# Hybrid layer: gated convolution, retention and biased attention with final RMSNorm

A Trainium2 kernel in Tile, and a series of changes to it. Each change is traced through the code, then its result is given.

The kernel splits every fp32 weight unit into a `hi` and a `lo` part, on `nc.scalar` and then `nc.vector` or `nc.gpsimd`, and multiplies those of `wi` on `nc.tensor` with the split input `xh` and `xl`. A first loop over eight chunks fills the `pa` and `pv` accumulators, and the loop over `STEPS` then computes the remaining projections. The `mid` and `then` tables hang the convolution, retention and attention stages on chosen steps. Their results go through `put_y` into `yh` and `yl`, which `out_part` multiplies with `wo` before the final normalisation and the stores. Pools with a fixed number of slots per tag (`ps` six, `acc` two, `pt` three, `st` four) hold the tiles; recorded data dependencies and slot releases order the engines.

## The inputs

The reference program's inputs, by name, type and shape:

~~~text
x: float32 [1, 256, 1024]
norm_g: float32 [1, 1024]
w_in: float32 [1, 1024, 3840]
conv_w: float32 [1, 31, 256]
conv_b: float32 [1, 256]
conv_ln_g: float32 [1, 256]
conv_ln_b: float32 [1, 256]
conv_pw_w: float32 [1, 256, 256]
conv_pw_b: float32 [1, 256]
w_out: float32 [1, 1024, 1024]
final_g: float32 [1024]
~~~

## The kernel

This version passes the check below.

~~~python
from contextlib import ExitStack
import numpy as np
import concourse.bass as bass
import concourse.tile as tile
from concourse import mybir
from concourse.masks import make_identity
from concourse._compat import with_exitstack
F32 = mybir.dt.float32
BF16 = mybir.dt.bfloat16
F32R = mybir.dt.float32r
AF = mybir.ActivationFunctionType
ALU = mybir.AluOpType
PSUM = bass.MemoryType.PSUM
P = 128
SEQ = 256
D = 1024
KC = D // P
HD = 64
TAPS = 31
RET_HEADS = 4
ATT_HEADS = 8
GW = 512
WARM = 7
RAW, PARTS = 7, 8
SPLIT_AHEAD, LOAD_AHEAD = 4, 6
ON_DVE = set(range(10))
A_VAL, A_GLU, A_GATE, R_Q, R_K, R_V, R_GATE, M_Q, M_K, M_V, M_GATE = (
    0, 256, 512, 768, 1024, 1280, 1536, 1792, 2304, 2816, 3328)
FIRST = [(A_VAL, P), (A_GLU, P), (A_VAL + P, P), (A_GLU + P, P), (R_V, 256), (R_GATE, 256)]
STEPS = ["rq0", "rk0", "rq1", "rk1", "ag0", "ag1"] + [f"mv{i}" for i in range(4)] + \
    [f"mg{i}" for i in range(4)] + ["mq0", "pw"] + [f"{a}{i}" for i in range(4) for a in ("mq", "mk")][1:]
SLOT = {"rq": R_Q, "rk": R_K, "ag": A_GATE, "mg": M_GATE, "mq": M_Q, "mk": M_K}
ROW = {"mv": M_V}
CH = 32
FILL = {"rq0": 4, "rk0": 5, "rq1": 4, "rk1": 4, "ag0": 4, "ag1": 5, "mv0": 5, "mv1": 5, "mv2": 5, "mv3": 5, "mg0": 5,
        "mg1": 5, "mg2": 6}
@with_exitstack
def hybrid(ctx: ExitStack, tc: tile.TileContext, xt, xn, wi, wo, taps, pw, fg, dec, bias, out):
    nc = tc.nc
    const = ctx.enter_context(tc.tile_pool(name="const", bufs=1))
    rawp = ctx.enter_context(tc.tile_pool(name="rawp", bufs=RAW))
    hlp = ctx.enter_context(tc.tile_pool(name="hlp", bufs=PARTS))
    work = ctx.enter_context(tc.tile_pool(name="work", bufs=2))
    psum = ctx.enter_context(tc.tile_pool(name="psum", bufs=6, space=PSUM))
    accp = ctx.enter_context(tc.tile_pool(name="accp", bufs=2, space=PSUM))
    ctx.enter_context(tc.manual_schedule())
    def bank(name):
        return psum.tile([P, 512], F32, name=name, tag="ps")
    def side(name):
        return accp.tile([P, 512], F32, name=name, tag="acc")
    w_of = lambda n: nc.const_aps.tensor(1.0, [P, n], BF16)
    p_warm = side("p_warm")
    for _ in range(WARM):
        nc.tensor.matmul(p_warm, w_of(P), w_of(512), start=True, stop=True)
    tiny = const.tile([P, 2], F32, name="tiny")
    nc.gpsimd.memset(tiny, 0.0)
    nc.scalar.activation(tiny[:, 1:2], tiny[:, 0:1], AF.Sigmoid)
    mhalf = const.tile([P, 8], F32, name="mhalf")
    nc.gpsimd.memset(mhalf, -0.5)
    ident = const.tile([P, P], F32, name="ident")
    make_identity(nc, ident)
    u = const.tile([P, 2, TAPS - 1 + SEQ], F32, name="u")
    nc.gpsimd.memset(u[:, :, :TAPS - 1], 0.0)
    units = []
    CUTS = [(0, 256, 1024)] + [(0, 1024)] * (KC - 1)
    for k in range(KC):
        for a, b in zip(CUTS[k], CUTS[k][1:]):
            units.append((wi, k * 2 * GW + a, b - a, f"g{k}_{a}"))
    ROWS = len(units)
    at_step, off = {}, KC * 2 * GW
    for name in STEPS:
        at_step[name] = len(units)
        if name == "pw":
            units.append((pw, 0, 512, name))
        else:
            units.append((wi, off, 2 * GW, name))
            off += 2 * GW
    WO = len(units)
    units += [(wo, h * KC * GW + 2 * i * GW, 2 * GW, f"o{h}_{i}") for i in range(4) for h in range(2)]
    raws, parts = {}, {}
    def load(j):
        src, off, n, name = units[j]
        raws[j] = rawp.tile([P, 1024], F32, name="raw_" + name, tag="raw")[:, :n]
        nc.sync.dma_start(out=raws[j], in_=src[:, off:off + n])
    def high(j):
        n, name = units[j][2:]
        hi = hlp.tile([P, 1024], F32R, name="hi_" + name, tag="hi")[:, :n]
        lo = hlp.tile([P, 1024], F32R, name="lo_" + name, tag="lo")[:, :n]
        nc.scalar.copy(out=hi, in_=raws[j])
        parts[j] = hi, lo
    def low(j):
        hi, lo = parts[j]
        eng = nc.vector if j in ON_DVE else nc.gpsimd
        eng.tensor_tensor(out=lo, in0=raws.pop(j), in1=hi.bitcast(F32), op=ALU.subtract)
    at = {"load": 0, "split": 0}
    def ahead(j):
        while at["load"] < min(len(units), j + LOAD_AHEAD + 1) or at["split"] < min(len(units), j + SPLIT_AHEAD + 1):
            if at["split"] < min(at["load"], j + SPLIT_AHEAD + 1) and at["load"] - at["split"] >= RAW - 1 or \
                    at["load"] >= min(len(units), j + LOAD_AHEAD + 1):
                high(at["split"])
                low(at["split"])
                at["split"] += 1
            else:
                load(at["load"])
                extra.get(at["load"], lambda: None)()
                at["load"] += 1
    xt_sb = const.tile([P, CH + KC * SEQ], F32, name="xt_sb", tag="xt_dec")
    xh = const.tile([P, KC, SEQ], F32R, name="xh")
    xl = const.tile([P, KC, SEQ], F32R, name="xl")
    xn_sb = const.tile([P, 2, D], F32, name="xn_sb")
    ch = const.tile([P, CH], F32, name="ch")
    cb = [ch[:, 8 + c:9 + c] for c in range(2)]
    lng = [ch[:, 10 + c:11 + c] for c in range(2)]
    lnb = [ch[:, 12 + c:13 + c] for c in range(2)]
    pwb = [ch[:, 14 + c:15 + c] for c in range(2)]
    tp = const.tile([P, 2, TAPS], F32, name="tp")
    dec_sb = const.tile([P, RET_HEADS, 384], F32, name="dec_sb", tag="xt_dec")
    bias_sb = {0: const.tile([P, 4, 384], F32, name="bias0")}
    fg_sb = const.tile([P, D], F32, name="fg_sb")
    def load_x(k0, k1):
        a, b = (0 if k0 == 0 else CH + k0 * SEQ), CH + k1 * SEQ
        nc.sync.dma_start(out=xt_sb[:, a:b], in_=xt[:, a:b])
    def load_fg():
        nc.sync.dma_start(out=fg_sb, in_=bass.AP(tensor=fg.tensor, offset=fg.offset, ap=[[0, P], [1, D]]))
    def load_bias(i):
        if i:
            bias_sb[i] = const.tile([P, 4, 384], F32, name="bias1", tag="xt_dec")
        nc.sync.dma_start(out=bias_sb[i], in_=bias[:, 4 * i:4 * i + 4])
    extra = {ROWS + 1: lambda: nc.sync.dma_start(out=tp, in_=taps),
             ROWS + 3: lambda: nc.sync.dma_start(out=dec_sb, in_=dec),
             ROWS + 9: lambda: load_bias(0),
             ROWS + 13: lambda: load_bias(1),
             WO + 7: load_fg}
    def x_chunk(k):
        src, g = xt_sb[:, CH + k * SEQ:CH + (k + 1) * SEQ], xt_sb[:, k:k + 1]
        if k == 0:
            nc.vector.tensor_scalar(xh[:, k], src, g, None, op0=ALU.mult)
        else:
            nc.scalar.activation(xh[:, k], src, AF.Copy, scale=g)
        nc.vector.scalar_tensor_tensor(xl[:, k], src, g, xh[:, k].bitcast(F32), op0=ALU.mult, op1=ALU.subtract)
    def rsqrt(dst, src, n, mul, add):
        t = work.tile([P, 8], F32, name="rs_t", tag="rs_t")[:, :n]
        nc.vector.tensor_scalar(t, src, mul, add, op0=ALU.mult, op1=ALU.add)
        nc.gpsimd.tensor_tensor(out=dst, in0=t, in1=mhalf[:, :n], op=ALU.pow)
    ss = const.tile([P, 2], F32, name="ss")
    rstd = const.tile([P, 2], F32, name="rstd")
    rb_sb = const.tile([P, SEQ], F32, name="rb_sb")
    def square(b):
        junk = work.tile([P, D], BF16, name="junk", tag="junk", bufs=1)
        nc.scalar.activation(junk, xn_sb[:, b], AF.Square, accum_out=ss[:, b:b + 1])
    def mm3(p, lh, ll, rh, rl, first, last):
        nc.tensor.matmul(p, lh, rh, start=first, stop=False)
        nc.tensor.matmul(p, ll, rh, start=False, stop=False)
        return nc.tensor.matmul(p, lh, rl, start=False, stop=last)
    pa = [bank(f"p_a{i}")[:, :SEQ] for i in range(4)]
    pv = [bank("p_rv0"), side("p_rv1")]
    def first_block(k, pieces):
        for w, part in ((0, 0), (0, 1), (1, 0)):
            for a, hi, lo in pieces:
                wt, xs = lo if w else hi, xl if part else xh
                flags = dict(start=(k == 0 and w == 0 and part == 0), stop=(k == KC - 1 and w == 1))
                n = wt.shape[1]
                for c in range(a // P, min(4, (a + n) // P)):
                    nc.tensor.matmul(pa[c], wt[:, c * P - a:(c + 1) * P - a], xs[:, k], **flags)
                if a + n > GW:
                    for b in range(2):
                        nc.tensor.matmul(pv[b], xs[:, k, b * P:(b + 1) * P], wt[:, n - GW:], **flags)
    j = 0
    load_x(0, 1)
    for k in range(KC):
        mine = list(range(j, j + len(CUTS[k]) - 1))
        for m in mine:
            load(m)
        if k in (0, 2, 4):
            load_x(k + 1, KC if k == 4 else k + 3)
        if k in (4, 6):
            nc.sync.dma_start(out=xn_sb[:, k // 6], in_=xn[:, k // 6])
        if k:
            x_chunk(k)
        high(mine[0])
        if k == 0:
            x_chunk(k)
        low(mine[0])
        for m in mine[1:]:
            high(m)
            low(m)
        if k in (6, 7):
            square(k - 6)
        if k == 7:
            rsqrt(rstd, ss, 2, 1.0 / D, 1e-6)
        for m, a in zip(mine, CUTS[k]):
            first_block(k, [(a, *parts.pop(m))])
        j += len(mine)
    nc.vector.tensor_copy(out=ch, in_=xt_sb[:, :CH])
    at["load"] = at["split"] = ROWS
    ahead(ROWS - 1)
    rb = side("p_rb")
    for b in range(2):
        nc.tensor.matmul(rb[:, b * P:(b + 1) * P], rstd[:, b:b + 1].to_broadcast([P, P]), ident, start=True, stop=True)
    nc.scalar.copy(out=rb_sb, in_=rb[:, :SEQ])
    mv = const.tile([P, 2, 512], F32, name="mv")
    mgate = const.tile([P, 4, SEQ], F32, name="mgate")
    rv = const.tile([P, 2, 256], F32, name="rv")
    rgate = const.tile([P, 2, 256], F32, name="rgate")
    def slot(name, between):
        hi, lo = parts.pop(at_step[name])
        p = bank("p_" + name)[:, :SEQ]
        for k in range(KC):
            s = slice(k * P, (k + 1) * P)
            nc.tensor.matmul(p, hi[:, s], xh[:, k], start=(k == 0), stop=False)
            nc.tensor.matmul(p, hi[:, s], xl[:, k], start=False, stop=False)
        for f in between:
            f()
        for k in range(KC):
            s = slice(k * P, (k + 1) * P)
            nc.tensor.matmul(p, lo[:, s], xh[:, k], start=False, stop=(k == KC - 1))
        return p
    row_banks = {}
    def row(name, between):
        hi, lo = parts.pop(at_step[name])
        g, i = name[:2], int(name[2])
        if i == 0:
            row_banks[g] = [bank(f"p_{g}{b}") for b in range(2)]
        for w in range(2):
            if w:
                for f in between:
                    f()
            for k in (2 * i, 2 * i + 1):
                s = slice((k % 2) * GW, (k % 2 + 1) * GW)
                for part in range(2 - w):
                    for b in range(2):
                        nc.tensor.matmul(row_banks[g][b], (xl if part else xh)[:, k, b * P:(b + 1) * P],
                                         (lo if w else hi)[:, s], start=(k == 0 and w == 0 and part == 0),
                                         stop=(k == KC - 1 and w == 1))
        return row_banks[g]
    def scaled(dst, p):
        nc.vector.tensor_tensor(out=dst, in0=p, in1=rb_sb, op=ALU.mult)
    yh = const.tile([P, KC, SEQ], F32R, name="yh")
    yl = const.tile([P, KC, SEQ], F32R, name="yl")
    def put_y(c, src):
        nc.scalar.copy(out=yh[:, c], in_=src)
        nc.vector.tensor_tensor(out=yl[:, c], in0=src, in1=yh[:, c].bitcast(F32), op=ALU.subtract)
    agate = const.tile([P, 2, SEQ], F32, name="agate")
    sh = const.tile([P, 2, SEQ], F32R, name="sh")
    sll = const.tile([P, 2, SEQ], F32R, name="sll")
    acc = [const.tile([P, SEQ], F32, name=f"acc{c}") for c in range(2)]
    sums = [side(f"sums{c}")[:, :SEQ] for c in range(2)]
    todo = [(c, t) for t in range(TAPS) for c in range(2)]
    def glu(c, val, gl):
        sg = work.tile([P, SEQ], F32, name="sg", tag="sg", bufs=1)
        scaled(sg, gl)
        nc.scalar.activation(sg, sg, AF.Sigmoid)
        scaled(val, val)
        nc.vector.tensor_tensor(out=u[:, c, TAPS - 1:], in0=val, in1=sg, op=ALU.mult)
    def fill(n):
        for c, t in todo[:n]:
            w = tp[:, c, t:t + 1]
            if t == 0:
                nc.vector.tensor_scalar(sums[c], u[:, c, :SEQ], w, cb[c], op0=ALU.mult, op1=ALU.add)
            else:
                to = acc if t == TAPS - 1 else sums
                nc.vector.scalar_tensor_tensor(to[c], u[:, c, t:t + SEQ], w, sums[c],
                                               op0=ALU.mult, op1=ALU.add)
        del todo[:n]
    yn = const.tile([P, 2, 256], F32, name="yn")
    def conv_norm():
        for b in range(2):
            p = bank(f"p_ln{b}")
            for c in range(2):
                nc.tensor.transpose(p[:, c * P:(c + 1) * P], acc[c][:, b * P:(b + 1) * P], ident)
            s6 = work.tile([P, 6], F32, name="ln_s", tag="ln_s")
            mvv = work.tile([P, 2], F32, name="ln_mv", tag="ln_mv")
            rs = work.tile([P, 1], F32, name="ln_r", tag="ln_r")
            nc.vector.bn_stats(out=s6, in_=p[:, :256])
            nc.vector.bn_aggr(out=mvv, in_=s6)
            rsqrt(rs, mvv[:, 1:2], 1, 1.0, 1e-5)
            norms.append((b, p, mvv, rs))
    norms = []
    def conv_scale():
        for b, p, mvv, rs in norms:
            nc.vector.tensor_scalar(yn[:, b], p[:, :256], mvv[:, 0:1], rs, op0=ALU.subtract, op1=ALU.mult)
    def conv_back():
        for c in range(2):
            p = bank(f"p_z{c}")[:, :SEQ]
            for b in range(2):
                nc.tensor.transpose(p[:, b * P:(b + 1) * P], yn[:, b, c * P:(c + 1) * P], ident)
            nc.scalar.activation(sh[:, c], p, AF.Silu, bias=lnb[c], scale=lng[c])
            nc.scalar.activation(p, p, AF.Silu, bias=lnb[c], scale=lng[c])
            nc.vector.tensor_tensor(out=sll[:, c], in0=p, in1=sh[:, c].bitcast(F32), op=ALU.subtract)
    def conv_point():
        pwh, pwl = parts.pop(at_step["pw"])
        for c in range(2):
            p = bank(f"p_pw{c}")[:, :SEQ]
            for k in range(2):
                s = slice(k * 256 + c * P, k * 256 + (c + 1) * P)
                mm3(p, pwh[:, s], pwl[:, s], sh[:, k], sll[:, k], k == 0, k == 1)
            nc.vector.scalar_tensor_tensor(p, p, pwb[c], agate[:, c], op0=ALU.add, op1=ALU.mult)
            put_y(c, p)
    rq, rk, st = {}, {}, {}
    def heads(p, name):
        t = work.tile([P, SEQ], F32, name=name, tag=name)
        scaled(t, p)
        return t
    def ret_scores(c):
        ps = [bank(f"p_st{2 * c + a}") for a in range(2)]
        for lhs, rhs, o, n in ((slice(0, P), slice(0, SEQ), 0, 256), (slice(P, SEQ), slice(P, SEQ), 256, P)):
            for a in range(2):
                r = slice(HD * a, HD * (a + 1))
                nc.tensor.matmul(ps[a][:, o:o + n], rk[c][r, lhs], rq[c][r, rhs], start=True, stop=True)
        for a in range(2):
            h = 2 * c + a
            st[h] = work.tile([P, 384], F32, name=f"st{h}", tag="st", bufs=4)
            nc.vector.tensor_tensor(out=st[h], in0=ps[a][:, :384], in1=dec_sb[:, h], op=ALU.mult)
    yr = const.tile([P, 2, 256], F32, name="yr")
    rets = []
    def ret_values():
        for b in range(2):
            p = bank(f"p_ro{b}")
            for h in range(RET_HEADS):
                hs = slice(h * HD, (h + 1) * HD)
                nc.tensor.matmul(p[:, hs], st[h][:, b * P:(b + 1) * P], rv[:, 0, hs], start=True, stop=(b == 0))
                if b:
                    nc.tensor.matmul(p[:, hs], st[h][:, SEQ:], rv[:, 1, hs], start=False, stop=True)
            mv_ = work.tile([P, RET_HEADS, 2], F32, name="gn_mv", tag="gn_mv")
            s6 = {}
            for h in range(RET_HEADS):
                hs = slice(h * HD, (h + 1) * HD)
                s6[h] = work.tile([P, 6], F32, name="gn_s", tag="gn_s", bufs=4)
                nc.vector.bn_stats(out=s6[h], in_=p[:, hs])
            for h in range(RET_HEADS):
                nc.vector.bn_aggr(out=mv_[:, h], in_=s6[h])
            rs = work.tile([P, RET_HEADS], F32, name="gn_r", tag="gn_r")
            rsqrt(rs, mv_[:, :, 1], RET_HEADS, 1.0, 1e-5)
            g3 = rgate[:, b].rearrange("p (h d) -> p h d", d=HD)
            nc.gpsimd.tensor_tensor(out=g3, in0=g3, in1=rs[:, :, None].to_broadcast([P, RET_HEADS, HD]), op=ALU.mult)
            p3 = p[:, :256].rearrange("p (h d) -> p h d", d=HD)
            nc.vector.tensor_tensor(out=p3, in0=p3, in1=mv_[:, :, 0:1].to_broadcast([P, RET_HEADS, HD]),
                                    op=ALU.subtract)
            rets.append(p)
    def ret_back():
        for b, p in enumerate(rets):
            nc.vector.tensor_tensor(out=yr[:, b], in0=p[:, :256], in1=rgate[:, b], op=ALU.mult)
        for c in range(2):
            p = bank(f"p_yr{c}")[:, :SEQ]
            for b in range(2):
                nc.tensor.transpose(p[:, b * P:(b + 1) * P], yr[:, b, c * P:(c + 1) * P], ident)
            put_y(2 + c, p)
    mq, mk, pt, pr = {}, {}, {}, {}
    def scores(hp):
        ps = [bank(f"p_sc{hp}{a}") for a in range(2)]
        for lhs, n, o in ((slice(P, 256), 256, 0), (slice(0, P), P, 256)):
            for a in range(2):
                r = slice(HD * a, HD * (a + 1))
                nc.tensor.matmul(ps[a][:, o:o + n], mq[hp][r, lhs], mk[hp][r, :n], start=True, stop=True)
        soft = []
        for a in range(2):
            h = 2 * hp + a
            pr[h] = work.tile([P, 384], F32, name="pr", tag="st", bufs=4)
            mn = work.tile([P, 2], F32, name="mn", tag="mn", bufs=4)
            sm = work.tile([P, 2], F32, name="sm", tag="sm", bufs=4)
            halves = ((1, slice(0, 256)), (0, slice(256, 384)))
            for b, s in halves:
                nc.vector.tensor_tensor_reduce(ps[a][:, s], ps[a][:, s], bias_sb[h // 4][:, h % 4, s], -0.125, 3.0e38,
                                               ALU.add, ALU.min, mn[:, b:b + 1])
                nc.scalar.activation(ps[a][:, s], ps[a][:, s], AF.Exp, bias=mn[:, b:b + 1], scale=-1.0,
                                     accum_out=sm[:, b:b + 1])
            soft.append((pr[h], ps[a], sm, halves))
        for p, e, sm, halves in soft:
            ri = work.tile([P, 2], F32, name="ri", tag="ri", bufs=4)
            nc.vector.reciprocal(ri, sm)
            for b, s in halves:
                nc.vector.tensor_scalar(p[:, s], e[:, s], ri[:, b:b + 1], None, op0=ALU.mult)
    def turn(hp):
        for a in range(2):
            h = 2 * hp + a
            p = bank(f"p_pt{h}")
            for o, s in ((0, 256), (P, 0), (256, P)):
                nc.tensor.transpose(p[:, o:o + P], pr[h][:, s:s + P], ident)
            pt[h] = work.tile([P, 384], F32, name="pt", tag="pt", bufs=3)
            (nc.scalar.copy if a else nc.vector.tensor_copy)(out=pt[h], in_=p[:, :384])
    def values(hp):
        p = bank(f"p_o{hp}")[:, :SEQ]
        for part in range(2):
            for a in range(2):
                h = 2 * hp + a
                hs, r = slice(h * HD, (h + 1) * HD), slice(HD * a, HD * (a + 1))
                if part == 0:
                    nc.tensor.matmul(p[r], mv[:, 0, hs], pt[h][:, :256], start=True, stop=False)
                else:
                    nc.tensor.matmul(p[r, P:], mv[:, 1, hs], pt[h][:, 256:], start=False, stop=True)
        nc.vector.tensor_tensor(out=p, in0=p, in1=mgate[:, hp], op=ALU.mult)
        put_y(4 + hp, p)
    first, mid, then = {}, {}, {}
    def plan(table, name, f, *args):
        table.setdefault(name, []).append(lambda: f(*args))
    def after(name, n):
        order = [s for s in STEPS if s != "pw"] + [f"o{k}" for k in range(4)]
        return order[order.index(name) + n]
    for c in range(2):
        plan(mid, after(f"rk{c}", 1), ret_scores, c)
    plan(mid, "mv0", ret_values)
    plan(then, "mv2", ret_back)
    plan(then, "mg3", conv_norm)
    plan(then, "mq0", conv_scale)
    plan(mid, "mk0", conv_back)
    plan(mid, "mk0", lambda: nc.scalar.activation(tiny[:, 1:2], tiny[:, 0:1], AF.Exp))
    plan(mid, "mk1", conv_point)
    for hp in range(4):
        k = f"mk{hp}"
        plan(mid, after(k, 1), scores, hp)
        plan(mid, after(k, 3), turn, hp)
        plan(mid, after(k, 4), values, hp)
    glu(0, pa[0], pa[1])
    glu(1, pa[2], pa[3])
    for b in range(2):
        nc.scalar.activation(rgate[:, b], pv[b][:, 256:], AF.Silu, scale=rstd[:, b:b + 1])
        nc.scalar.activation(rv[:, b], pv[b][:, :256], AF.Copy, scale=rstd[:, b:b + 1])
    for name in STEPS:
        g, i = name[:2], name[-1]
        ahead(at_step[name])
        for f in first.get(name, ()):
            f()
        between = mid.get(name, ())
        if g == "pw":
            for f in between:
                f()
        elif g in ROW:
            ps = row(name, between)
            if i == "3":
                for b in range(2):
                    nc.scalar.activation(mv[:, b], ps[b], AF.Copy, scale=rstd[:, b:b + 1])
        else:
            p = slot(name, between)
            if g in ("ag", "mg"):
                t = (agate if g == "ag" else mgate)[:, int(i)]
                scaled(t, p)
                nc.scalar.activation(t, t, AF.Silu)
            else:
                {"rq": rq, "rk": rk, "mq": mq, "mk": mk}[g][int(i)] = heads(p, g)
        for f in then.get(name, ()):
            f()
        fill(FILL.get(name, 0))
    ss2 = const.tile([P, 2, 3], F32, name="ss2")
    ps = {}
    def out_part(half, b, c0, k):
        p = ps[half, b, c0]
        n = p.shape[1]
        hi, lo = parts[WO + 2 * (k // 2) + half]
        c0 += (k % 2) * GW
        s = slice(b * P, (b + 1) * P)
        mm3(p, yh[:, k, s], yl[:, k, s], hi[:, c0:c0 + n], lo[:, c0:c0 + n], k == 0, k == KC - 1)
    keys = [(half, b, c0, n) for b in range(2) for half in range(2)
            for c0, n in (((0, 256), (256, 256)) if half and b else ((0, 512),))]
    for half, b, c0, n in keys:
        ps[half, b, c0] = (side if half and b else bank)(f"p_out{half}{b}{c0}")[:, :n]
    for k in range(4):
        ahead(WO + 2 * k)
        for half, b, c0, _ in keys[:2]:
            out_part(half, b, c0, k)
        for f in mid.get(f"o{k}", ()):
            f()
        for half, b, c0, _ in keys[2:]:
            out_part(half, b, c0, k)
        for f in then.get(f"o{k}", ()):
            f()
    for b in range(2):
        rs = slice(b * P, (b + 1) * P)
        pieces = [key for key in ps if key[1] == b]
        t = work.tile([P, 2], F32, name="fin_t", tag="fin_t")
        r = work.tile([P, 1], F32, name="fin_r", tag="fin_r")
        yg = work.tile([P, 768], F32, name="yg", tag="yg", bufs=1)
        early = 768 if b else GW
        if b == 0:
            for k in range(4, 7):
                for half, _, c0 in pieces:
                    out_part(half, b, c0, k)
        for i, (half, _, c0) in enumerate(pieces):
            for k in range(4 if b else 7, 8):
                out_part(half, b, c0, k)
            p = ps[half, b, c0]
            n = p.shape[1]
            cs = slice(half * GW + c0, half * GW + c0 + n)
            y = xn_sb[:, b, cs]
            now, old = t[:, i % 2:i % 2 + 1], t[:, 1 - i % 2:2 - i % 2]
            nc.vector.tensor_tensor(out=y, in0=p, in1=y, op=ALU.add)
            if cs.stop <= early:
                nc.gpsimd.tensor_tensor(out=yg[:, cs], in0=y, in1=fg_sb[:, cs], op=ALU.mult)
            if i != 2:
                junk = work.tile([P, D], BF16, name="junk", tag="junk", bufs=1)
                nc.scalar.activation(junk[:, :n], y, AF.Square, accum_out=ss2[:, b, i:i + 1])
            if i == 0:
                nc.vector.tensor_scalar(now, ss2[:, b, 0:1], 1.0 / D, 1e-6, op0=ALU.mult, op1=ALU.add)
            elif i == 1:
                nc.vector.scalar_tensor_tensor(now, ss2[:, b, i:i + 1], 1.0 / D, old, op0=ALU.mult, op1=ALU.add)
            else:
                sq = work.tile([P, 256], F32, name="sq", tag="sq", bufs=1)
                nc.vector.tensor_tensor_reduce(sq, y, y, 1.0 / D, old, ALU.mult, ALU.add, now)
        nc.gpsimd.tensor_tensor(out=r, in0=now, in1=mhalf[:, :1], op=ALU.pow)
        o = xn_sb[:, b]
        nc.vector.scalar_tensor_tensor(o[:, early:], o[:, early:], r, fg_sb[:, early:], op0=ALU.mult, op1=ALU.mult)
        nc.sync.dma_start(out=out[rs, early:], in_=o[:, early:])
        cs = slice(0, 256 if b else GW)
        nc.scalar.activation(o[:, cs], yg[:, cs], AF.Copy, scale=r)
        nc.scalar.dma_start(out=out[rs, cs], in_=o[:, cs])
        if b:
            nc.vector.tensor_scalar(o[:, 256:early], yg[:, 256:early], r, None, op0=ALU.mult)
            nc.sync.dma_start(out=out[rs, 256:early], in_=o[:, 256:early])
def _constants():
    h = np.arange(RET_HEADS, dtype=np.float64)
    log_g = np.log1p(-np.exp2(-5.0 - h))
    j = np.arange(P)[:, None]
    i = np.arange(SEQ)[None, :]
    diff = np.concatenate([i - j, (i - j)[:, :P]], axis=1).astype(np.float64)
    dec = np.where(diff >= 0, np.exp(log_g[:, None, None] * np.maximum(diff, 0.0)), 0.0) * HD ** -0.5
    p = np.arange(P)[:, None]
    d = np.concatenate([P + p - np.arange(SEQ)[None, :], p - np.arange(P)[None, :]], axis=1).astype(np.float64)
    slopes = 8.0 * 2.0 ** (-8.0 * (np.arange(ATT_HEADS) + 1.0) / ATT_HEADS)
    bias = -slopes[:, None] * np.where(d >= 0, d, 1e35)[:, None, :]
    return (np.ascontiguousarray(dec.transpose(1, 0, 2).astype(np.float32)), bias.astype(np.float32))
def kernel(x, norm_g, w_in, conv_w, conv_b, conv_ln_g, conv_ln_b, conv_pw_w, conv_pw_b, w_out, final_g):
    import concourse.bacc as _bacc
    from concourse.bass_utils import run_bass_kernel_spmd as _run
    f = lambda a: np.ascontiguousarray(np.asarray(a))
    x2 = f(x)[0]
    w3 = f(w_in)[0].reshape(KC, P, -1).transpose(1, 0, 2)
    groups = [FIRST]
    for name in STEPS:
        if name[:2] in SLOT:
            groups.append([(SLOT[name[:2]] + int(name[2]) * P, P)])
        elif name[-1] == "0" and name[:2] in ROW:
            groups.append([(ROW[name[:2]], GW)])
    wi = np.concatenate(
        [np.concatenate([w3[:, :, a:a + n] for a, n in g], axis=2).reshape(P, -1) for g in groups], axis=1)
    wo3 = f(w_out)[0].reshape(KC, P, D).transpose(1, 0, 2)
    wo = np.concatenate([wo3[:, :, h * GW:(h + 1) * GW].reshape(P, -1) for h in range(2)], axis=1)
    by_part = lambda a: f(a)[0].reshape(-1, P).T
    chan = np.concatenate([by_part(norm_g), by_part(conv_b), by_part(conv_ln_g), by_part(conv_ln_b),
                           by_part(conv_pw_b), np.zeros((P, 16), np.float32)], axis=1)
    dec, bias = _constants()
    arrays = {
        "xt": np.concatenate([chan, x2.reshape(SEQ, KC, P).transpose(2, 1, 0).reshape(P, -1)], axis=1),
        "xn": x2.reshape(2, P, D).transpose(1, 0, 2),
        "wi": wi,
        "wo": wo,
        "taps": f(conv_w)[0].reshape(TAPS, 2, P).transpose(2, 1, 0),
        "pw": f(conv_pw_w)[0].reshape(2, P, 256).transpose(1, 0, 2).reshape(P, -1),
        "fg": f(final_g),
        "dec": dec,
        "bias": bias,
    }
    arrays = {"in_" + k: np.ascontiguousarray(v) for k, v in arrays.items()}
    nc = _bacc.Bacc("TRN2", target_bir_lowering=False, num_devices=1)
    args = [nc.dram_tensor(k, v.shape, mybir.dt.from_np(v.dtype), kind="ExternalInput").ap()
            for k, v in arrays.items()]
    args.append(nc.dram_tensor("out_0", (SEQ, D), F32, kind="ExternalOutput").ap())
    with tile.TileContext(nc, schedule_with_timeline_sim=True) as tc:
        hybrid(tc, *args)
    r = _run(nc, [arrays], core_ids=[0])
    return r.results[0]["out_0"].reshape(1, SEQ, D)
~~~

## The check

Each version is built for the chip and then run in the instruction-level simulator with its race detector on. The run must end, and the outputs must be finite and agree with the reference within bounds. A version can fail by a data race (a PSUM bank conflict among them), a semaphore race, a deadlock, NaN or inf, wrong values, a read of memory that it has not written, or a refusal by the build. The simulator fills memory that was never written with NaN and refuses most reads of bytes that still belong to an earlier tile. Tile gives a tile its slot at its first write; tiles of one tag take their slots in the order in which the code first writes them, while other ready work may be reordered; a deadlock over slots is found when the kernel is built.

## Change 1, to the kernel above

~~~diff
--- before.py
+++ after.py
@@ -407,9 +407,12 @@
     plan(mid, "mk1", conv_point)
     for hp in range(4):
         k = f"mk{hp}"
+        if hp > 1:
+            plan(mid, after(k, 1), values, hp - 2)
         plan(mid, after(k, 1), scores, hp)
         plan(mid, after(k, 3), turn, hp)
-        plan(mid, after(k, 4), values, hp)
+    plan(mid, "o2", values, 2)
+    plan(mid, "o3", values, 3)
     glu(0, pa[0], pa[1])
     glu(1, pa[2], pa[3])
     for b in range(2):
~~~

The change moves `values(0)` and `values(1)` into the steps that run `scores(2)` and `scores(3)`, and plans `values(2)` and `values(3)` at `o2` and `o3`. Two things are to be checked: whether every `pt` tile that `turn` writes can get one of the tag's three slots, and whether `yh` and `yl` chunks 4 to 7 are written before `out_part` reads them.

Each `turn(hp)` writes two tiles of tag `pt`, `bufs=3`, and only `values(hp)` reads them. The lists now hold `turn(0)` at `mq2`; `turn(1)`, `values(0)` at `mq3`; `turn(2)`, `values(1)` at `o0`; `turn(3)`, `values(2)` at `o2`; `values(3)` at `o3`. From `turn(1)` on, the second tile is a fourth one. Its copy waits for the `values` call behind it and keeps its `p_pt` bank meanwhile.

That `values` call needs one more of the six `ps` slots. At `mq3` `p_mq3`, `p_pt2`, `p_pt3` and `p_o0` make four. At `o0` `p_out000`, `p_out100`, `p_pt4`, `p_pt5` and `p_o1` make five. At `o2` three `p_out` tiles from `bank` with `p_pt6`, `p_pt7` and `p_o2` make six. The matmuls therefore run, free two `pt` slots, and the waiting copy proceeds.

`put_y(4 + hp)` writes chunks 4 to 7 at `mq3`, `o0`, `o2` and `o3`. The `o` loop calls `out_part` with `k` from 0 to 3 only; chunks 4 to 7 are read in the last loop, behind all four writes.

Verdict: it passes the check.

Result: the version passed the check.

## Change 2, to the kernel above

~~~diff
--- before.py
+++ after.py
@@ -172,7 +172,7 @@
         for m in mine:
             load(m)
         if k in (0, 2, 4):
-            load_x(k + 1, KC if k == 4 else k + 3)
+            load_x(k + 1, min(k + 3, KC))
         if k in (4, 6):
             nc.sync.dma_start(out=xn_sb[:, k // 6], in_=xn[:, k // 6])
         if k:
~~~

The change replaces the end bound of the three `load_x` calls in the first loop with `min(k + 3, KC)`. Two things are to be checked: whether the `load_x` calls together write every column of `xt_sb` that `x_chunk` reads, and whether `dec_sb` and `bias1`, which share the tag `xt_dec`, take the slot only after the last read of its earlier tile.

`load_x(k0, k1)` copies up to column `CH + k1 * SEQ`, with `CH` 32 and `SEQ` 256. `load_x(0, 1)` writes columns 0 to 287. Inside the loop `k = 0` gives `load_x(1, 3)`, columns 288 to 799; `k = 2` gives `load_x(3, 5)`, columns 800 to 1311; `k = 4` gives `min(7, 8)`, so `load_x(5, 7)`, columns 1312 to 1823. The tuple `(0, 2, 4)` holds no later `k`. `xt_sb` has 32 + 2048 = 2080 columns, and `x_chunk(7)` reads 1824 to 2079 as `src`. Those 256 columns have no writer.

The last code line to read `xt_sb` is `nc.vector.tensor_copy(out=ch, in_=xt_sb[:, :CH])`. `ahead(ROWS - 1)` follows it and reaches `dec_sb` at `ROWS + 3`. `bias1` comes with unit `ROWS + 13`, which `ahead` loads at `mv1`, behind `ret_scores(1)` at `ag0`. The shared slot changes hands in order.

The run stops earlier, at `k = 7` of the first loop, where `nc.scalar.activation(xh[:, k], src, AF.Copy, scale=g)` reads memory of `xt_sb` that was never written. Chunk 7 is a term of every projection that reads `xh`.

Verdict: it reads memory that it has not written, or goes out of bounds.

Result: the version read memory that it had not written, or went out of bounds.

~~~text
RuntimeError: Attempt to read data for sbuf tensor xt_sb_95 (id: 10) accessed memory that's uninitialized
~~~

## Change 3, on top of change 1

~~~diff
--- before.py
+++ after.py
@@ -20,10 +20,10 @@
 RET_HEADS = 4
 ATT_HEADS = 8
 GW = 512
-WARM = 7
+WARM = 8
 RAW, PARTS = 7, 8
 SPLIT_AHEAD, LOAD_AHEAD = 4, 6
-ON_DVE = set(range(10))
+ON_DVE = set(range(11))
 A_VAL, A_GLU, A_GATE, R_Q, R_K, R_V, R_GATE, M_Q, M_K, M_V, M_GATE = (
     0, 256, 512, 768, 1024, 1280, 1536, 1792, 2304, 2816, 3328)
 FIRST = [(A_VAL, P), (A_GLU, P), (A_VAL + P, P), (A_GLU + P, P), (R_V, 256), (R_GATE, 256)]
@@ -62,10 +62,10 @@
     u = const.tile([P, 2, TAPS - 1 + SEQ], F32, name="u")
     nc.gpsimd.memset(u[:, :, :TAPS - 1], 0.0)
     units = []
-    CUTS = [(0, 256, 1024)] + [(0, 1024)] * (KC - 1)
     for k in range(KC):
-        for a, b in zip(CUTS[k], CUTS[k][1:]):
-            units.append((wi, k * 2 * GW + a, b - a, f"g{k}_{a}"))
+        for i in range(2 if k < 2 else 1):
+            n = GW if k < 2 else 2 * GW
+            units.append((wi, k * 2 * GW + i * GW, n, f"g{k}_{i}"))
     ROWS = len(units)
     at_step, off = {}, KC * 2 * GW
     for name in STEPS:
@@ -117,8 +117,8 @@
     dec_sb = const.tile([P, RET_HEADS, 384], F32, name="dec_sb", tag="xt_dec")
     bias_sb = {0: const.tile([P, 4, 384], F32, name="bias0")}
     fg_sb = const.tile([P, D], F32, name="fg_sb")
-    def load_x(k0, k1):
-        a, b = (0 if k0 == 0 else CH + k0 * SEQ), CH + k1 * SEQ
+    def load_x(k):
+        a, b = (0 if k == 0 else CH + k * SEQ), CH + (k + 1) * SEQ
         nc.sync.dma_start(out=xt_sb[:, a:b], in_=xt[:, a:b])
     def load_fg():
         nc.sync.dma_start(out=fg_sb, in_=bass.AP(tensor=fg.tensor, offset=fg.offset, ap=[[0, P], [1, D]]))
@@ -156,40 +156,41 @@
     pv = [bank("p_rv0"), side("p_rv1")]
     def first_block(k, pieces):
         for w, part in ((0, 0), (0, 1), (1, 0)):
-            for a, hi, lo in pieces:
+            for i, hi, lo in pieces:
                 wt, xs = lo if w else hi, xl if part else xh
                 flags = dict(start=(k == 0 and w == 0 and part == 0), stop=(k == KC - 1 and w == 1))
-                n = wt.shape[1]
-                for c in range(a // P, min(4, (a + n) // P)):
-                    nc.tensor.matmul(pa[c], wt[:, c * P - a:(c + 1) * P - a], xs[:, k], **flags)
-                if a + n > GW:
+                if i == 0:
+                    for c in range(4):
+                        nc.tensor.matmul(pa[c], wt[:, c * P:(c + 1) * P], xs[:, k], **flags)
+                else:
                     for b in range(2):
-                        nc.tensor.matmul(pv[b], xs[:, k, b * P:(b + 1) * P], wt[:, n - GW:], **flags)
+                        nc.tensor.matmul(pv[b], xs[:, k, b * P:(b + 1) * P], wt, **flags)
     j = 0
-    load_x(0, 1)
+    load_x(0)
     for k in range(KC):
-        mine = list(range(j, j + len(CUTS[k]) - 1))
+        mine = [j, j + 1] if k < 2 else [j]
         for m in mine:
             load(m)
-        if k in (0, 2, 4):
-            load_x(k + 1, KC if k == 4 else k + 3)
-        if k in (4, 6):
-            nc.sync.dma_start(out=xn_sb[:, k // 6], in_=xn[:, k // 6])
-        if k:
-            x_chunk(k)
+        if k < KC - 1:
+            load_x(k + 1)
+        if k in (3, 5):
+            nc.sync.dma_start(out=xn_sb[:, k // 4], in_=xn[:, k // 4])
         high(mine[0])
-        if k == 0:
-            x_chunk(k)
+        x_chunk(k)
         low(mine[0])
         for m in mine[1:]:
             high(m)
             low(m)
-        if k in (6, 7):
-            square(k - 6)
-        if k == 7:
+        if k in (5, 6):
+            square(k - 5)
+        if k == 6:
             rsqrt(rstd, ss, 2, 1.0 / D, 1e-6)
-        for m, a in zip(mine, CUTS[k]):
-            first_block(k, [(a, *parts.pop(m))])
+        if k < 2:
+            for i, m in enumerate(mine):
+                first_block(k, [(i, *parts.pop(m))])
+        else:
+            hi, lo = parts.pop(j)
+            first_block(k, [(i, hi[:, i * GW:(i + 1) * GW], lo[:, i * GW:(i + 1) * GW]) for i in range(2)])
         j += len(mine)
     nc.vector.tensor_copy(out=ch, in_=xt_sb[:, :CH])
     at["load"] = at["split"] = ROWS
@@ -397,7 +398,7 @@
         order = [s for s in STEPS if s != "pw"] + [f"o{k}" for k in range(4)]
         return order[order.index(name) + n]
     for c in range(2):
-        plan(mid, after(f"rk{c}", 1), ret_scores, c)
+        plan(mid, after("rk1", 1), ret_scores, c)
     plan(mid, "mv0", ret_values)
     plan(then, "mv2", ret_back)
     plan(then, "mg3", conv_norm)
~~~

The change cuts the first two weight groups into halves, loads `xt_sb` one chunk at a time, runs `square` and `rsqrt` one step earlier, and plans both `ret_scores` calls at `ag0`. Two things are to be checked: whether `first_block` pairs each `hi` and `lo` slice with its `pa` or `pv` columns, and whether the `psum` slots cover four `p_st` tiles beside the open `p_ag0`.

`FIRST` lays out each 1024-column group as four blocks of 128 for the convolution, then 256 for `R_V` and 256 for `R_GATE`. For `k < 2` unit `i` starts at `k * 2 * GW + i * GW` and is 512 wide; for later `k` the slices `i * GW:(i + 1) * GW` cut `hi` and `lo` at the same column. Piece 0 therefore feeds `pa[0]` to `pa[3]` and piece 1 both `pv` tiles, with three products each. `start` is true once per accumulator, and each has its own bank.

`load_x(0)` and `load_x(k + 1)` for `k` 0 to 6 cover all eight chunks. `xn_sb` halves arrive at `k` 3 and 5, ahead of `square` at 5 and 6, and `rsqrt` follows both squares.

At `ag0` the open `p_ag0` and `p_st0` to `p_st3` take five of six `ps` slots. `p_rk1` was emptied by `heads`. Each `p_st` tile is emptied by one `nc.vector` multiply into tag `st`, whose `bufs=4` hold `st[0]` to `st[3]`. `rq` and `rk` keep two tiles each in two slots, so both calls find their operands.

Verdict: it passes the check.

Result: the version passed the check.

## Change 4, on top of change 3

~~~diff
--- before.py
+++ after.py
@@ -20,7 +20,7 @@
 RET_HEADS = 4
 ATT_HEADS = 8
 GW = 512
-WARM = 8
+WARM = 9
 RAW, PARTS = 7, 8
 SPLIT_AHEAD, LOAD_AHEAD = 4, 6
 ON_DVE = set(range(11))
@@ -32,6 +32,7 @@
 SLOT = {"rq": R_Q, "rk": R_K, "ag": A_GATE, "mg": M_GATE, "mq": M_Q, "mk": M_K}
 ROW = {"mv": M_V}
 CH = 32
+LAST = 256
 FILL = {"rq0": 4, "rk0": 5, "rq1": 4, "rk1": 4, "ag0": 4, "ag1": 5, "mv0": 5, "mv1": 5, "mv2": 5, "mv3": 5, "mg0": 5,
         "mg1": 5, "mg2": 6}
 @with_exitstack
@@ -444,7 +445,7 @@
         for f in then.get(name, ()):
             f()
         fill(FILL.get(name, 0))
-    ss2 = const.tile([P, 2, 3], F32, name="ss2")
+    ss2 = const.tile([P, 2, 2], F32, name="ss2")
     ps = {}
     def out_part(half, b, c0, k):
         p = ps[half, b, c0]
@@ -456,7 +457,7 @@
     keys = [(half, b, c0, n) for b in range(2) for half in range(2)
             for c0, n in (((0, 256), (256, 256)) if half and b else ((0, 512),))]
     for half, b, c0, n in keys:
-        ps[half, b, c0] = (side if half and b else bank)(f"p_out{half}{b}{c0}")[:, :n]
+        ps[half, b, c0] = bank(f"p_out{half}{b}{c0}")[:, :n]
     for k in range(4):
         ahead(WO + 2 * k)
         for half, b, c0, _ in keys[:2]:
@@ -472,14 +473,8 @@
         pieces = [key for key in ps if key[1] == b]
         t = work.tile([P, 2], F32, name="fin_t", tag="fin_t")
         r = work.tile([P, 1], F32, name="fin_r", tag="fin_r")
-        yg = work.tile([P, 768], F32, name="yg", tag="yg", bufs=1)
-        early = 768 if b else GW
-        if b == 0:
-            for k in range(4, 7):
-                for half, _, c0 in pieces:
-                    out_part(half, b, c0, k)
         for i, (half, _, c0) in enumerate(pieces):
-            for k in range(4 if b else 7, 8):
+            for k in range(4, 8):
                 out_part(half, b, c0, k)
             p = ps[half, b, c0]
             n = p.shape[1]
@@ -487,12 +482,11 @@
             y = xn_sb[:, b, cs]
             now, old = t[:, i % 2:i % 2 + 1], t[:, 1 - i % 2:2 - i % 2]
             nc.vector.tensor_tensor(out=y, in0=p, in1=y, op=ALU.add)
-            if cs.stop <= early:
-                nc.gpsimd.tensor_tensor(out=yg[:, cs], in0=y, in1=fg_sb[:, cs], op=ALU.mult)
             if i != 2:
                 junk = work.tile([P, D], BF16, name="junk", tag="junk", bufs=1)
                 nc.scalar.activation(junk[:, :n], y, AF.Square, accum_out=ss2[:, b, i:i + 1])
             if i == 0:
+                nc.gpsimd.tensor_tensor(out=y, in0=y, in1=fg_sb[:, cs], op=ALU.mult)
                 nc.vector.tensor_scalar(now, ss2[:, b, 0:1], 1.0 / D, 1e-6, op0=ALU.mult, op1=ALU.add)
             elif i == 1:
                 nc.vector.scalar_tensor_tensor(now, ss2[:, b, i:i + 1], 1.0 / D, old, op0=ALU.mult, op1=ALU.add)
@@ -500,15 +494,12 @@
                 sq = work.tile([P, 256], F32, name="sq", tag="sq", bufs=1)
                 nc.vector.tensor_tensor_reduce(sq, y, y, 1.0 / D, old, ALU.mult, ALU.add, now)
         nc.gpsimd.tensor_tensor(out=r, in0=now, in1=mhalf[:, :1], op=ALU.pow)
-        o = xn_sb[:, b]
-        nc.vector.scalar_tensor_tensor(o[:, early:], o[:, early:], r, fg_sb[:, early:], op0=ALU.mult, op1=ALU.mult)
-        nc.sync.dma_start(out=out[rs, early:], in_=o[:, early:])
-        cs = slice(0, 256 if b else GW)
-        nc.scalar.activation(o[:, cs], yg[:, cs], AF.Copy, scale=r)
-        nc.scalar.dma_start(out=out[rs, cs], in_=o[:, cs])
-        if b:
-            nc.vector.tensor_scalar(o[:, 256:early], yg[:, 256:early], r, None, op0=ALU.mult)
-            nc.sync.dma_start(out=out[rs, 256:early], in_=o[:, 256:early])
+        for cs in (slice(0, 256), slice(256, GW)) if b else (slice(0, GW),):
+            nc.scalar.activation(xn_sb[:, b, cs], xn_sb[:, b, cs], AF.Copy, scale=r)
+            nc.scalar.dma_start(out=out[rs, cs], in_=xn_sb[:, b, cs])
+        nc.vector.scalar_tensor_tensor(xn_sb[:, b, GW:], xn_sb[:, b, GW:], r, fg_sb[:, GW:],
+                                       op0=ALU.mult, op1=ALU.mult)
+        nc.sync.dma_start(out=out[rs, GW:], in_=xn_sb[:, b, GW:])
 def _constants():
     h = np.arange(RET_HEADS, dtype=np.float64)
     log_g = np.log1p(-np.exp2(-5.0 - h))
~~~

The change takes all `p_out` tiles from `bank`, removes `yg`, scales the first `GW` output columns in place, and regroups the last `out_part` calls. Two things are to be checked: whether `Square` reads `y` before the `nc.gpsimd` multiply by `fg_sb` overwrites it, and whether `turn(3)` and `values(2)` can get their `psum` and `pt` slots while the `p_out` tiles are open.

At `i == 0` the code issues the `nc.vector` add into `y`, then `AF.Square` reading `y`, then the `nc.gpsimd` multiply with `out=y`. The multiply overwrites bytes that the recorded `Square` reads, so it waits for it. Columns from `GW` on keep their unscaled values for the later sums. The first place holds.

All five `p_out` tiles now have tag `ps`, with six slots. They are first written at `o0` and stay open until `out_part` with `k` 7 in the last loop, which comes behind `k` 6 and its `yh[:, 6]`. One slot remains at `o2`, where `turn(3)` precedes `values(2)`.

`values(1)` has freed `pt[2]` and `pt[3]`, so `pt[6]` takes the third `pt` slot beside `pt[4]` and `pt[5]`, and `p_pt6` is released. `p_pt7` then takes the sixth `ps` slot. Its copy into `pt[7]` needs a `pt` slot, which `values(2)` must free by reading `pt[4]` and `pt[5]`. `values(2)` first needs a `ps` slot for `p_o2`. Five are held by tiles waiting for its `put_y(6)`, the sixth by `p_pt7`, waiting for `pt[7]`. The circle is closed.

Verdict: it deadlocks.

Result: the version deadlocked.

~~~text
DeadlockException: Deadlock detected!
Tile p_o2_1537 (needed by I-1538, InstMatmult from kernel.py::390) is waiting for a slot of tag 'ps' of pool 'psum' (bufs=6); all of that tag's slots are held by p_out000_1415, p_out010_1417, p_out100_1416, p_out110_1418, p_out11256_1419, p_pt7_1531.
Tile pt_1535 (needed by I-1536, InstTensorCopy from kernel.py::382) is waiting for a slot of tag 'pt' (without tag= or offset=, a tile's tag is its name) of pool 'work' (bufs=3); all of that tag's slots are held by pt_1436, pt_1442, pt_1529.
If the tiles on a line above must be live at the same time, raise bufs= for their tag or give some of them another tag.
  line 551, in kernel: with tile.TileContext(nc, schedule_with_timeline_sim=True) as tc:
~~~
